# Zero fills moved to Pool, gate-row building moved to the end of the first attention head, and the order of the value matmuls in stick-breaking attention

A Trainium2 kernel in raw Bass, reviewed for correctness before it was run.

## The reference

~~~python
import math
import jax, jax.numpy as jnp
from jax import lax
import numpy as np
D_MODEL = 1024
BATCH = 1
SEQ = 512
DEPTH = 2
EPS = 1e-6
DA_HEADS = 8
DA_QK_DIM = 64
DA_V_DIM = 2 * DA_QK_DIM
DA_WIDTH = DA_HEADS * DA_V_DIM
Q_BLOCK = 128
ML_HEADS = 4
ML_QK_DIM = 128
ML_V_DIM = 256
ML_WIDTH = ML_HEADS * ML_V_DIM
ML_CHUNK = 128
CONV_WIDTH = 4
SG_GROUPS = 8
SG_CHUNK = 128
SG_WIDTH = 2 * D_MODEL
SG_GROUP_DIM = SG_WIDTH // SG_GROUPS
EVEN_SIZES = (
    DA_HEADS * 2 * DA_QK_DIM,
    DA_HEADS * 2 * DA_QK_DIM,
    DA_WIDTH,
    DA_WIDTH,
    2 * ML_HEADS * ML_QK_DIM,
    ML_WIDTH,
    ML_HEADS,
    ML_HEADS,
    ML_WIDTH,
    ML_WIDTH,
)
EVEN_IN = sum(EVEN_SIZES)
ODD_SIZES = (SG_WIDTH, SG_WIDTH, SG_WIDTH)
ODD_IN = sum(ODD_SIZES)
def _split(t, sizes):
    out, off = [], 0
    for n in sizes:
        out.append(t[..., off:off + n])
        off += n
    return out
def rmsnorm(x, g):
    xf = x.astype(jnp.float32)
    y = xf * lax.rsqrt(jnp.mean(xf * xf, axis=-1, keepdims=True) + EPS)
    return (y * g.astype(jnp.float32)).astype(x.dtype)
def causal_dwconv(x, w, b):
    S = x.shape[1]
    xp = jnp.pad(x, ((0, 0), (CONV_WIDTH - 1, 0), (0, 0)))
    return sum(w[j] * xp[:, j:j + S] for j in range(CONV_WIDTH)) + b
def diff_attention(q, k, v, lam):
    B, S = q.shape[:2]
    nb = S // Q_BLOCK
    qb = (q * DA_QK_DIM ** -0.5).reshape(B, nb, Q_BLOCK, DA_HEADS, 2, DA_QK_DIM)
    qb = qb.transpose(1, 0, 3, 4, 2, 5)
    kt = k.transpose(0, 2, 3, 1, 4)
    vt = v.transpose(0, 2, 1, 3)
    k_pos = jnp.arange(S)
    def block(args):
        qi, i = args
        s = jnp.einsum('bhcqd,bhckd->bhcqk', qi, kt).astype(jnp.float32)
        q_pos = i * Q_BLOCK + jnp.arange(Q_BLOCK)
        s = jnp.where(k_pos[None, :] <= q_pos[:, None], s, -jnp.inf)
        p = jax.nn.softmax(s, axis=-1)
        a = p[:, :, 0] - lam * p[:, :, 1]
        return jnp.einsum('bhqk,bhkv->bhqv', a.astype(vt.dtype), vt)
    o = lax.map(block, (qb, jnp.arange(nb)))
    return o.transpose(1, 0, 3, 2, 4).reshape(B, S, DA_HEADS, DA_V_DIM)
def mlstm_chunkwise(q, k, v, i_pre, f_pre):
    B, S, H, dk = q.shape
    dv = v.shape[-1]
    L = ML_CHUNK
    nc = S // L
    f32 = jnp.float32
    def chunks(t):
        t = t.astype(f32).reshape(B, nc, L, H, *t.shape[3:])
        return jnp.moveaxis(t, 3, 1)
    qc = chunks(q) * dk ** -0.5
    kc = chunks(k)
    vc = chunks(v)
    ic = chunks(i_pre)
    lf = jax.nn.log_sigmoid(chunks(f_pre))
    bcum = jnp.cumsum(lf, axis=-1)
    b_last = bcum[..., -1]
    g = b_last[..., None] - bcum + ic
    def step(carry, inp):
        C, n, m = carry
        bl, gs, ks, vs = inp
        m_new = jnp.maximum(bl + m, jnp.max(gs, axis=-1))
        decay = jnp.exp(bl + m - m_new)
        w = jnp.exp(gs - m_new[..., None])
        C_new = decay[..., None, None] * C + jnp.einsum('bhl,bhlk,bhlv->bhkv', w, ks, vs)
        n_new = decay[..., None] * n + jnp.einsum('bhl,bhlk->bhk', w, ks)
        return (C_new, n_new, m_new), (C, n, m)
    init = (jnp.zeros((B, H, dk, dv), f32), jnp.zeros((B, H, dk), f32), jnp.zeros((B, H), f32))
    xs = (jnp.moveaxis(b_last, 2, 0), jnp.moveaxis(g, 2, 0),
          jnp.moveaxis(kc, 2, 0), jnp.moveaxis(vc, 2, 0))
    _, (C_prev, n_prev, m_prev) = lax.scan(step, init, xs)
    C_prev = jnp.moveaxis(C_prev, 0, 2)
    n_prev = jnp.moveaxis(n_prev, 0, 2)
    m_prev = jnp.moveaxis(m_prev, 0, 2)
    causal = jnp.tril(jnp.ones((L, L), dtype=bool))
    log_d = bcum[..., :, None] - bcum[..., None, :] + ic[..., None, :]
    log_d = jnp.where(causal, log_d, -jnp.inf)
    log_inter = bcum + m_prev[..., None]
    m_t = jnp.maximum(log_inter, jnp.max(log_d, axis=-1))
    dmat = jnp.exp(log_d - m_t[..., None])
    inter_w = jnp.exp(log_inter - m_t)
    qk = jnp.einsum('bhctd,bhcsd->bhcts', qc, kc) * dmat
    num = (jnp.einsum('bhcts,bhcsv->bhctv', qk, vc)
           + inter_w[..., None] * jnp.einsum('bhctd,bhcdv->bhctv', qc, C_prev))
    den = jnp.sum(qk, axis=-1) + inter_w * jnp.einsum('bhctd,bhcd->bhct', qc, n_prev)
    h = num / jnp.maximum(jnp.abs(den), jnp.exp(-m_t))[..., None]
    h = jnp.moveaxis(h, 1, 3).reshape(B, S, H, dv)
    return h.astype(q.dtype)
def even_mixer(h, layer, w_in, b_igate, b_fgate, conv_w, conv_b,
               lambda_q1, lambda_k1, lambda_q2, lambda_k2, da_head_g, ml_head_g, w_out):
    B, S, _ = h.shape
    p = jnp.einsum('bsd,de->bse', h, w_in)
    da_q, da_k, da_v, da_z, ml_qk, ml_v, ml_i, ml_f, ml_o, ml_z = _split(p, EVEN_SIZES)
    f32 = jnp.float32
    lam_init = 0.8 - 0.6 * math.exp(-0.3 * layer)
    lam = (jnp.exp(jnp.dot(lambda_q1.astype(f32), lambda_k1.astype(f32)))
           - jnp.exp(jnp.dot(lambda_q2.astype(f32), lambda_k2.astype(f32))) + lam_init)
    o_a = diff_attention(da_q.reshape(B, S, DA_HEADS, 2, DA_QK_DIM),
                         da_k.reshape(B, S, DA_HEADS, 2, DA_QK_DIM),
                         da_v.reshape(B, S, DA_HEADS, DA_V_DIM), lam)
    o_a = rmsnorm(o_a, da_head_g) * (1.0 - lam_init)
    y_a = o_a.reshape(B, S, DA_WIDTH) * jax.nn.silu(da_z)
    qk = jax.nn.silu(causal_dwconv(ml_qk, conv_w, conv_b))
    ml_q, ml_k = _split(qk, (ML_HEADS * ML_QK_DIM, ML_HEADS * ML_QK_DIM))
    hm = mlstm_chunkwise(ml_q.reshape(B, S, ML_HEADS, ML_QK_DIM),
                         ml_k.reshape(B, S, ML_HEADS, ML_QK_DIM),
                         ml_v.reshape(B, S, ML_HEADS, ML_V_DIM),
                         ml_i + b_igate, ml_f + b_fgate)
    hm = hm * jax.nn.sigmoid(ml_o).reshape(B, S, ML_HEADS, ML_V_DIM)
    hm = rmsnorm(hm, ml_head_g)
    y_b = hm.reshape(B, S, ML_WIDTH) * jax.nn.silu(ml_z)
    y = jnp.concatenate([y_a, y_b], axis=-1)
    return jnp.einsum('bse,ed->bsd', y, w_out)
def odd_mixer(h, sg_norm_g, w_in, w_spatial, b_spatial, w_out):
    B, S, _ = h.shape
    nc = S // SG_CHUNK
    p = jnp.einsum('bsd,de->bse', h, w_in)
    u, v, z = _split(p, ODD_SIZES)
    u = jax.nn.gelu(u)
    v = rmsnorm(jax.nn.gelu(v), sg_norm_g)
    vg = v.reshape(B, nc, SG_CHUNK, SG_GROUPS, SG_GROUP_DIM)
    causal = jnp.tril(jnp.ones((SG_CHUNK, SG_CHUNK), dtype=w_spatial.dtype))
    wm = w_spatial * causal
    vs = jnp.einsum('gts,bcsgd->bctgd', wm, vg) + b_spatial.T[None, None, :, :, None]
    y = u * vs.reshape(B, S, SG_WIDTH) * jax.nn.silu(z)
    return jnp.einsum('bse,ed->bsd', y, w_out)
def first_inputs(seed: int = 0) -> dict:
    key = jax.random.key(seed)
    ks = jax.random.split(key, 24)
    f32 = jnp.float32
    def nrm(k, shape, scale):
        return jax.random.normal(k, shape, f32) * scale
    def gain(k, n):
        return 1.0 + 0.05 * jax.random.normal(k, (n,), f32)
    return {
        "x": nrm(ks[0], (BATCH, SEQ, D_MODEL), 1.0),
        "l0_pre_g": gain(ks[1], D_MODEL),
        "l0_w_in": nrm(ks[2], (D_MODEL, EVEN_IN), D_MODEL ** -0.5),
        "l0_b_igate": nrm(ks[3], (ML_HEADS,), 0.1),
        "l0_b_fgate": 3.0 + nrm(ks[4], (ML_HEADS,), 0.5),
        "l0_conv_w": nrm(ks[5], (CONV_WIDTH, 2 * ML_HEADS * ML_QK_DIM), CONV_WIDTH ** -0.5),
        "l0_conv_b": nrm(ks[6], (2 * ML_HEADS * ML_QK_DIM,), 0.02),
        "l0_lambda_q1": nrm(ks[7], (DA_QK_DIM,), 0.1),
        "l0_lambda_k1": nrm(ks[8], (DA_QK_DIM,), 0.1),
        "l0_lambda_q2": nrm(ks[9], (DA_QK_DIM,), 0.1),
        "l0_lambda_k2": nrm(ks[10], (DA_QK_DIM,), 0.1),
        "l0_da_head_g": gain(ks[11], DA_V_DIM),
        "l0_ml_head_g": gain(ks[12], ML_V_DIM),
        "l0_w_out": nrm(ks[13], (DA_WIDTH + ML_WIDTH, D_MODEL), (DA_WIDTH + ML_WIDTH) ** -0.5),
        "l0_post_g": gain(ks[14], D_MODEL),
        "l1_pre_g": gain(ks[15], D_MODEL),
        "l1_w_in": nrm(ks[16], (D_MODEL, ODD_IN), D_MODEL ** -0.5),
        "l1_sg_norm_g": gain(ks[17], SG_WIDTH),
        "l1_w_spatial": nrm(ks[18], (SG_GROUPS, SG_CHUNK, SG_CHUNK), SG_CHUNK ** -0.5),
        "l1_b_spatial": 1.0 + nrm(ks[19], (SG_GROUPS, SG_CHUNK), 0.1),
        "l1_w_out": nrm(ks[20], (SG_WIDTH, D_MODEL), SG_WIDTH ** -0.5),
        "l1_post_g": gain(ks[21], D_MODEL),
    }
def first_block(x, l0_pre_g, l0_w_in, l0_b_igate, l0_b_fgate, l0_conv_w, l0_conv_b,
              l0_lambda_q1, l0_lambda_k1, l0_lambda_q2, l0_lambda_k2, l0_da_head_g,
              l0_ml_head_g, l0_w_out, l0_post_g,
              l1_pre_g, l1_w_in, l1_sg_norm_g, l1_w_spatial, l1_b_spatial, l1_w_out, l1_post_g):
    layers = [
        (l0_pre_g, l0_post_g, (l0_w_in, l0_b_igate, l0_b_fgate, l0_conv_w, l0_conv_b,
                               l0_lambda_q1, l0_lambda_k1, l0_lambda_q2, l0_lambda_k2,
                               l0_da_head_g, l0_ml_head_g, l0_w_out)),
        (l1_pre_g, l1_post_g, (l1_sg_norm_g, l1_w_in, l1_w_spatial, l1_b_spatial, l1_w_out)),
    ]
    h = x
    for l in range(DEPTH):
        pre_g, post_g, params = layers[l]
        hn = rmsnorm(h, pre_g)
        if l % 2 == 0:
            y = even_mixer(hn, l, *params)
        else:
            y = odd_mixer(hn, *params)
        h = h + rmsnorm(y, post_g)
    return h
DEPTH_2 = 1
N_META = 16
CONV_WIDTH_2 = 3
D_CONV = D_MODEL
CONV_GROUPS = 16
SB_HEAD_DIM = 64
SB_HEADS = 16
D_ATTN = SB_HEADS * SB_HEAD_DIM
N_BRANCH = 2
D_IN = 3 * D_CONV + 3 * D_ATTN + N_BRANCH * D_MODEL
D_FF = 2816
RMS_EPS = 1e-6
def rms_norm(x, g):
    xf = x.astype(jnp.float32)
    y = xf * lax.rsqrt(jnp.mean(xf * xf, axis=-1, keepdims=True) + RMS_EPS)
    return (y * g.astype(jnp.float32)).astype(x.dtype)
def causal_dwconv_2(x, w):
    k, c = w.shape
    return lax.conv_general_dilated(
        x, w.reshape(k, 1, c).astype(x.dtype),
        window_strides=(1,), padding=[(k - 1, 0)],
        dimension_numbers=("NWC", "WIO", "NWC"),
        feature_group_count=c)
def stick_breaking_attention(q, k, v):
    seq_len = q.shape[1]
    scale = 1.0 / math.sqrt(q.shape[-1])
    bounds = [(0, N_META)] + [(s, min(s + Q_BLOCK, seq_len))
                              for s in range(N_META, seq_len, Q_BLOCK)]
    outs = []
    for q0, q1 in bounds:
        qb = q[:, q0:q1]
        kb = k[:, :q1]
        vb = v[:, :q1].astype(jnp.float32)
        z = jnp.einsum("bqhd,bkhd->bhqk", qb, kb,
                       preferred_element_type=jnp.float32) * scale
        t_idx = jnp.arange(q0, q1)[:, None]
        s_idx = jnp.arange(q1)[None, :]
        causal = s_idx < t_idx
        log_beta = jax.nn.log_sigmoid(z)
        log_fail = jnp.where(causal, log_beta - z, 0.0)
        survive = lax.cumsum(log_fail, axis=3, reverse=True) - log_fail
        a = jnp.where(causal, jnp.exp(log_beta + survive), 0.0)
        o = jnp.einsum("bhqk,bkhd->bqhd", a, vb)
        outs.append(o.astype(v.dtype))
    return jnp.concatenate(outs, axis=1)
def hybrid_mixer(xn, w_in, conv_w_mix, w_proj_conv, w_proj_attn, b_gate, w_out):
    bsz, seq_len, _ = xn.shape
    h = xn @ w_in
    splits = np.cumsum([D_CONV, D_CONV, D_CONV, D_ATTN, D_ATTN, D_ATTN, D_MODEL])
    b_c, c_c, h_c, q, k, v, g_conv, g_attn = jnp.split(h, list(splits), axis=-1)
    y_conv = b_c * causal_dwconv_2(c_c * h_c, conv_w_mix)
    branch_conv = y_conv @ w_proj_conv
    hd = (bsz, seq_len, SB_HEADS, SB_HEAD_DIM)
    o = stick_breaking_attention(q.reshape(hd), k.reshape(hd), v.reshape(hd))
    branch_attn = o.reshape(bsz, seq_len, D_ATTN) @ w_proj_attn
    gate_conv = jax.nn.sigmoid(g_conv + b_gate[0])
    gate_attn = jax.nn.sigmoid(g_attn + b_gate[1])
    merged = gate_conv * branch_conv + gate_attn * branch_attn
    return merged @ w_out
def conv_gated_mlp(xn, w_up_gate, conv_w_ffn, w_down):
    u, g = jnp.split(xn @ w_up_gate, 2, axis=-1)
    u = causal_dwconv_2(u, conv_w_ffn)
    return (jax.nn.gelu(u) * g) @ w_down
def second_inputs(seed: int = 0) -> dict:
    key = jax.random.key(seed)
    ks = jax.random.split(key, 16)
    f32 = jnp.float32
    def normal(k, shape, scale):
        return jax.random.normal(k, shape, f32) * scale
    def gain(k):
        return 1.0 + normal(k, (DEPTH_2, D_MODEL), 0.05)
    return {
        "x": normal(ks[0], (BATCH, SEQ, D_MODEL), 1.0),
        "meta_tokens": normal(ks[1], (N_META, D_MODEL), 1.0),
        "g_pre_mix": gain(ks[2]),
        "w_in": normal(ks[3], (DEPTH_2, D_MODEL, D_IN), D_MODEL ** -0.5),
        "conv_w_mix": normal(ks[4], (DEPTH_2, CONV_WIDTH_2, D_CONV), CONV_WIDTH_2 ** -0.5),
        "w_proj_conv": normal(ks[5], (DEPTH_2, D_CONV, D_MODEL), D_CONV ** -0.5),
        "w_proj_attn": normal(ks[6], (DEPTH_2, D_ATTN, D_MODEL), D_ATTN ** -0.5),
        "b_gate": normal(ks[7], (DEPTH_2, N_BRANCH, D_MODEL), 0.02),
        "w_out": normal(ks[8], (DEPTH_2, D_MODEL, D_MODEL), D_MODEL ** -0.5),
        "g_post_mix": gain(ks[9]),
        "g_pre_ffn": gain(ks[10]),
        "w_up_gate": normal(ks[11], (DEPTH_2, D_MODEL, 2 * D_FF), D_MODEL ** -0.5),
        "conv_w_ffn": normal(ks[12], (DEPTH_2, CONV_WIDTH_2, D_FF), CONV_WIDTH_2 ** -0.5),
        "w_down": normal(ks[13], (DEPTH_2, D_FF, D_MODEL), D_FF ** -0.5),
        "g_post_ffn": gain(ks[14]),
    }
def second_block(x, meta_tokens, g_pre_mix, w_in, conv_w_mix, w_proj_conv, w_proj_attn,
              b_gate, w_out, g_post_mix, g_pre_ffn, w_up_gate, conv_w_ffn, w_down,
              g_post_ffn):
    bsz = x.shape[0]
    meta = jnp.broadcast_to(meta_tokens[None].astype(x.dtype), (bsz, N_META, D_MODEL))
    h = jnp.concatenate([meta, x], axis=1)
    for layer in range(DEPTH_2):
        mix = hybrid_mixer(rms_norm(h, g_pre_mix[layer]), w_in[layer], conv_w_mix[layer],
                           w_proj_conv[layer], w_proj_attn[layer], b_gate[layer],
                           w_out[layer])
        h = h + rms_norm(mix, g_post_mix[layer])
        ffn = conv_gated_mlp(rms_norm(h, g_pre_ffn[layer]), w_up_gate[layer],
                             conv_w_ffn[layer], w_down[layer])
        h = h + rms_norm(ffn, g_post_ffn[layer])
    return h[:, N_META:, :]
def setup_inputs(seed=0):
    out = dict(first_inputs(seed))
    for name, value in second_inputs(seed + 1).items():
        if name != "x":
            out[name + "_2"] = value
    return out
def reference(
    x, l0_pre_g, l0_w_in, l0_b_igate, l0_b_fgate, l0_conv_w, l0_conv_b, l0_lambda_q1,
    l0_lambda_k1, l0_lambda_q2, l0_lambda_k2, l0_da_head_g, l0_ml_head_g, l0_w_out, l0_post_g,
    l1_pre_g, l1_w_in, l1_sg_norm_g, l1_w_spatial, l1_b_spatial, l1_w_out, l1_post_g,
    meta_tokens_2, g_pre_mix_2, w_in_2, conv_w_mix_2, w_proj_conv_2, w_proj_attn_2, b_gate_2,
    w_out_2, g_post_mix_2, g_pre_ffn_2, w_up_gate_2, conv_w_ffn_2, w_down_2, g_post_ffn_2,
):
    x = first_block(
        x, l0_pre_g, l0_w_in, l0_b_igate, l0_b_fgate, l0_conv_w, l0_conv_b, l0_lambda_q1,
        l0_lambda_k1, l0_lambda_q2, l0_lambda_k2, l0_da_head_g, l0_ml_head_g, l0_w_out,
        l0_post_g, l1_pre_g, l1_w_in, l1_sg_norm_g, l1_w_spatial, l1_b_spatial, l1_w_out,
        l1_post_g,
    )
    return second_block(
        x, meta_tokens_2, g_pre_mix_2, w_in_2, conv_w_mix_2, w_proj_conv_2, w_proj_attn_2,
        b_gate_2, w_out_2, g_post_mix_2, g_pre_ffn_2, w_up_gate_2, conv_w_ffn_2, w_down_2,
        g_post_ffn_2,
    )
_drawn_inputs = setup_inputs
def setup_inputs(seed=0):
    import zlib
    import numpy as np
    out = dict(_drawn_inputs(seed))
    spreads = {}
    factors = {'l0_b_igate': 64.0,
     'l0_conv_b': 3.16,
     'l0_lambda_q2': 5.565,
     'l0_lambda_k2': 27.493,
     'b_gate_2': 8.0,
     'l0_lambda_q1': 64.0,
     'l0_lambda_k1': 64.0}
    for name, (base, spread) in spreads.items():
        noise = np.random.default_rng([zlib.crc32(name.encode()), seed]).standard_normal(out[name].shape)
        drawn = base * np.exp(spread * noise) if base else spread * noise
        out[name] = __import__('jax').numpy.asarray(drawn.astype(out[name].dtype))
    for name, factor in factors.items():
        out[name] = (out[name] * factor).astype(out[name].dtype)
    return out
~~~

## The kernel before

This version passed the check below.

Parts that the change does not touch are left out, as marked.

~~~python
import math
from contextlib import ExitStack
import concourse.bass as bass
from concourse import mybir
ALU = mybir.AluOpType
ACT = mybir.ActivationFunctionType
F32 = mybir.dt.float32
F32R = mybir.dt.float32r
BF16 = mybir.dt.bfloat16
AX_X = mybir.AxisListType.X
P = 128
EPS = 1e-6
MASKED = -1e30
LAM_INIT = 0.8 - 0.6 * math.exp(-0.3 * 0)
NSLOT = 4
WARM = 36
WARM_ROWS = (8, 26, 0, 0)
AHEAD = 3
def weight_slot(const, it, per):
    assert per % NSLOT == 0
    return (const + NSLOT - 1) % NSLOT, const // NSLOT + (per // NSLOT) * it
def need(eng, sem, n):
# ... lines 23 to 43 left out
):
    _, T, D = x.shape
    KD = D // P
    NT = T // P
    NM = meta_tokens_2.shape[0]
    TF = NM + T
    MA = 4
    A0 = NM - MA
    TA = TF - A0
    QD = l0_lambda_q1.shape[0]
    HD = D // (2 * QD)
    HM = l0_b_igate.shape[0]
    KW = l0_conv_w.shape[0]
    KF = w_down_2.shape[1] // P
    HS = D // QD
    KW2 = conv_w_mix_2.shape[1]
    NP = KD
    SG = l1_w_spatial.shape[0]
    GROWS = 32 + HM
    MAP = [slice(c * QD, (c + 1) * QD) for c in range(2)]
# ... lines 64 to 76 left out
    ROWS = [
# ... lines 78 to 94 left out
    N_FIRST_LOADS, N_ROW_LOADS = len(ROWS[0]) + 4 + 2, len(ROWS[1]) + len(ROWS[2])
    with ExitStack() as ctx:
        def sem(name):
            return ctx.enter_context(nc.semaphore(name))
        def sems(stage, names):
            return {n: sem(f"{stage}_{n}") for n in names.split()}
        place = [(nc.sbuf_base + 31) // 32 * 32]
# ... lines 102 to 158 left out
        X = region(2 * KD * TF * 4)
        x_hi = sb(X, "x_hi", [P, KD, TF], F32R)
        x_lo = sb(X, "x_lo", [P, KD, TF], F32R)
        A = region(2 * KD * TA * 4)
        B = region(2 * KD * TA * 4)
        W = region(nc.sbuf_usable_end - place[0] - 64)
# ... lines 165 to 180 left out
        JUNCTION_BYTES = 5 * D * 4
        AT_W = (W[2] - W[0] - JUNCTION_BYTES) // 32 * 32
# ... lines 183 to 240 left out
        VW = 2 * P + 2
# ... lines 242 to 273 left out
        AB = [A[0], A[0], B[2]]
# ... lines 275 to 281 left out
        X_ = again(X)
        c_hi = sb(X_, "c_hi", [P, KD, TA], F32R)
        c_lo = sb(X_, "c_lo", [P, KD, TA], F32R)
        AB = [A[0], A[0], B[2]]
# ... lines 286 to 321 left out
        hl_ms = sb(w_, "hl_ms", [P, 2, MA])
        hl_rs = sb(w_, "hl_rs", [P, 2, MA])
        def bank(name, n=1):
            return ctx.enter_context(nc.psum_tensor(name, [P, n, 512], F32))
        pj = bank("pj", 2)
        zz = bank("zz", 2)
        tr = bank("tr", 2)
        tt, rb = tr[:, 0:1, :], tr[:, 1:2, :]
        oa = bank("oa", 2)
        oo, aux = oa[:, 0:1, :], oa[:, 1:2, :]
        rows_of = {0: (zz, oa, tr, zz), 1: (zz, pj, oa, tr), 2: (oa, zz, pj, tr), 3: (zz, oa, pj, tr), 4: (oa, tr, pj, zz)}
        FIRST_BANKS = [(oa[:, 0, :], pj[:, 0, :]), (oa[:, 1, :], pj[:, 1, :]), (zz[:, 0, :], oa[:, 0, :]),
                       (zz[:, 1, :], zz[:, 0, :])]
        FIRST_UP = [(oa[:, 0, :], pj[:, 0, :]), (oa[:, 1, :], pj[:, 1, :])]
        x_in = [sem(f"x_in{t}") for t in range(NT)]
        raw_in = [sem(f"raw_in{s}") for s in range(NSLOT)]
        hi_done = sem("hi_done")
        lo_done = sem("lo_done")
        tile_done = sem("tile_done")
        act_chain = sem("act_chain")
        dve_chain = sem("dve_chain")
        S = sems("setup", "rows_in first_in meta_in zeros consts ones turned copied lam_step meta_step")
        N = sems("norm", "done summed power1 gained residual squared power2 scaled turned rounded split eps")
        gains_in = [sem(f"gains_in{q}") for q in range(5)]
        G = sems("gates", "copied moved_f step")
        DA = sems("diff", "qhi khi qk v vturned vtok tanh zs scores nmax exp probs turned probsT pv square o mean power "
                          "scaled oturned y yhi ylo")
        ML = sems("mlstm", "conv_in conv silu_t qk v vturned vtok kturned ktok rows spread dmask enm products weights "
                           "update state den num tanh_o h square sums mean power diag spread_r tanh_z zs y yhi "
                           "ylo")
        SV = sems("spatial", "loaded masked turned half gelu sums mean power")
        SU = sems("gating", "gelu tanh z scaled mixed y yhi ylo")
        MX = sems("mix", "half q k v b c x g conv vturned vtok z log w a turned probsT pv o ychi yclo pc "
                         "meta_step ahi alo pa mhi mlo")
        GATE_STEP = {name: i + 1 for i, name in enumerate("f log rows weights turned columns".split())}
        LAM_STEP = {name: i + 1 for i, name in enumerate("dots products exp lam".split())}
        META_STEP = {name: i + 1 for i, name in enumerate(
            "even scores logs weights probs turned probsT values out".split())}
        HL = sems("halo", "step")
        SETUP_META = {name: i + 1 for i, name in enumerate("square power scaled turned rounded split".split())}
        HALO_STEP = {name: i + 1 for i, name in enumerate(
            "part kept whole added turned square1 sum1 mean1 power1 square2 sum2 mean2 power2 split".split())}
        FF = sems("ffn", "half u conv gelu y yhi ylo")
        out_stored = sem("out_stored")
        DIFF_COLS = (0, D, 2 * D, 3 * D)
        MQ, MK, MV, MG = 4 * D, 4 * D + HM * P, 5 * D, 6 * D
        MO = MG + 2 * HM
        MZ = MO + D
        MIX_COLS = (3 * D, 4 * D, 5 * D, 0, D, 2 * D, 6 * D, 7 * D)
        HALF = [slice(0, TA // 2), slice(TA // 2, TA)]
        FULL = [slice(0, TF // 2), slice(TF // 2, TF)]
        HN, FN = TA // 2, TF // 2
        ROUND_O = ((), (), (), (), (0, 1, 2, 3), (4, 5), (6,), ())
# ... lines 375 to 444 left out
        def _(pool):
            for m in (ident, ident_b, mask_le, mask_lt, mask_ge, mask_meta):
                pool.memset(m[:], 0.0)
            zeros = pool.memset(own_head[:], 1.0)
            zeros.then_inc(S["zeros"], 1)
            pool.wait_ge(S["zeros"], 1)
            for m in (ident, ident_b):
                pool.affine_select(out=m[:], in_=m[:], compare_op=ALU.not_equal, fill=1.0, base=0,
# ... lines 453 to 463 left out
            pool.affine_select(out=own_head[:, QD:P], in_=own_head[:, QD:P], compare_op=ALU.is_ge, fill=0.0, base=-NM,
                               pattern=[[0, QD]], channel_multiplier=1).then_inc(S["consts"], 1)
            for r in (1, 2):
                for name, src in ROWS[r]:
                    a = col[name][1]
                    pool.dma_start(vrow[a:a + src.shape[0], r, :], src).then_inc(S["rows_in"], 16)
            pool.dma_start(mt[:, :], meta_tokens_2).then_inc(S["meta_in"], 16)
            pool.dma_start(gmeta[:, :], g_pre_mix_2[0].partition_broadcast(NM)).then_inc(S["meta_in"], 16)
            def power(mean, done, n):
                pool.wait_ge(mean, n)
                pool.tensor_tensor(rstd[:, 0:NT], ms[:, 0:NT], half[:, 0:NT], ALU.pow).then_inc(done, 1)
            eps = Chain(pool, N["eps"])
            def row_power(ready, n, dst, src, done):
                pool.wait_ge(ready, n)
                rows, width = src.shape
                eps(pool.tensor_scalar(src, src, EPS, None, ALU.add))
                pool.tensor_tensor(dst, src, half[0:rows, 0:width], ALU.pow).then_inc(done, 1)
            def power1(q, t):
                row_power(N["summed"], NT * (q - 1) + t + 1, n_rs[:, t:t + 1], n_ms[:, t:t + 1], N["power1"])
            def power2(q, t):
                row_power(N["squared"], NT * q + t + 1, n_rs[:, NT + t:NT + t + 1], n_ms[:, NT + t:NT + t + 1],
                          N["power2"])
            pool.wait_ge(S["ones"], 1)
            for t in range(NT):
                power2(0, t)
            row_power(S["meta_step"], SETUP_META["square"], m_ms[:, 1:2], m_ms[:, 0:1], S["meta_step"])
            with pool.Fori(0, HD) as i:
                power(DA["mean"], DA["power"], i + 1)
            with pool.Fori(0, HM) as i:
                power(ML["mean"], ML["power"], i + 1)
            for t in range(NT):
                power1(1, t)
                power2(1, t)
            pool.wait_ge(tile_done, O_0 + 2 * KD + NSLOT)
            pool.dma_start(wsp[:], l1_w_spatial.rearrange("g t s -> t g s")).then_inc(SV["loaded"], 16)
            pool.dma_start(brow[:], l1_b_spatial.rearrange("(a g) t -> a g t", a=1)).then_inc(SV["loaded"], 16)
            pool.wait_ge(SV["loaded"], 32)
            pool.affine_select(out=wsp[:], in_=wsp[:], compare_op=ALU.is_ge, fill=0.0, base=0,
                               pattern=[[0, SG], [-1, P]], channel_multiplier=1).then_inc(SV["masked"], 1)
            power(SV["mean"], SV["power"], 1)
            power1(2, 0)
            power2(2, 0)
            power1(2, 1)
            power2(2, 1)
            power1(2, 2)
            power1(2, 3)
            power2(2, 2)
            power2(2, 3)
# ... lines 512 to 524 left out
        def _(act):
# ... lines 526 to 553 left out
            def round_row(q, t):
                act.wait_ge(N["turned"], NT * q + t + 1)
                for b in range(2):
                    act.activation(x_hi[:, b * (KD // 2):(b + 1) * (KD // 2), NM + t * P:NM + (t + 1) * P],
                                   rows_of[q][t][:, b, :].rearrange("p (k n) -> p k n", n=P),
                                   ACT.Copy).then_inc(N["rounded"], 1)
            act.dma_start(gains[0][:, 0, :], l0_pre_g.partition_broadcast(P)).then_inc(gains_in[0], 16)
            act.wait_ge(S["ones"], 1)
            act.activation(ms[:], half[:], ACT.Square)
            for t in range(NT):
# ... lines 564 to 568 left out
            for j, v in enumerate((l0_lambda_q1, l0_lambda_k1, l0_lambda_q2, l0_lambda_k2)):
                act.dma_start(lamv[:, j, :], v.rearrange("(a d) -> a d", a=1)).then_inc(S["first_in"], 16)
            round_row(0, 2)
            round_row(0, 3)
            for name, src in ROWS[0]:
                a = col[name][1]
                act.dma_start(vrow[a:a + src.shape[0], 0, :], src).then_inc(S["first_in"], 16)
            for j, v in enumerate((l0_b_igate, l0_b_fgate)):
                act.dma_start(bif[:, j:j + 1], v.rearrange("(d a) -> d a", a=1)).then_inc(S["first_in"], 16)
            split(G_0 + 2)
            act.wait_ge(S["meta_in"], 32)
            act.activation(squares0[0:NM, :], mt[:], ACT.Square, scale=D ** -0.5,
                           accum_out=m_ms[:, 0:1]).then_inc(S["meta_step"], 1)
            split(G_0 + AHEAD)
            finished(G_0)
            act.activation(gate[:], pj[0:2 * HM, 0, :], ACT.Copy).then_inc(G["copied"], 1)
            act.wait_ge(G["copied"], 1)
            act.dma_start(gf[:], gate[HM:2 * HM, :]).then_inc(G["moved_f"], 16)
            act.wait_ge(S["meta_step"], SETUP_META["turned"])
            act.activation(x_hi[:, :, 0:NM], rb[:, 0, 0:KD * NM].rearrange("p (k t) -> p k t", k=KD),
                           ACT.Copy).then_inc(S["meta_step"], 1)
            def gate_steps(b):
                if b == 1:
                    act.wait_ge(G["step"], GATE_STEP["f"])
                    link(act.activation(gt[:], gf[:], ACT.Abs))
                    link(act.activation(gt[:], gt[:], ACT.Exp, scale=-1.0))
                    act.activation(gt[:], gt[:], ACT.Ln, bias=1.0).then_inc(G["step"], 1)
                if b == 3:
                    act.wait_ge(G["step"], GATE_STEP["rows"])
                    for c in range(NT):
                        ch = slice(c * P, (c + 1) * P)
# ... lines 600 to 611 left out
            def square_o(hd):
                act.wait_ge(DA["pv"], (hd + 1) * NT)
                for t in range(NT):
                    at = slice(t * P, (t + 1) * P)
# ... lines 616 to 620 left out
            def head(hd, par, prev=True, prev2=True):
                for b in range(4):
# ... lines 623 to 650 left out
                    if not prev and b == 1:
                        act.wait_ge(S["lam_step"], LAM_STEP["products"])
                        act.activation(lame[:], aux[:, 0, 8:10], ACT.Exp).then_inc(S["lam_step"], 1)
                    if not prev:
                        gate_steps(b)
# ... lines 656 to 698 left out
            square_o(h7)
            act.activation(o_sb[:], oo[:, 0, :], ACT.Copy).then_inc(DA["o"], 1)
            conv_tanh(0)
            conv_tanh(1)
            split(M_0 + 8)
            taken(5)
            act.wait_ge(ML["spread"], 3)
            act.activation(m_enm0[:], oo[:, 0, :], ACT.Exp, scale=-1.0).then_inc(ML["enm"], 1)
            def ml_tail(hd):
                for v in range(2):
# ... lines 709 to 724 left out
            def ml_head(hd):
# ... lines 726 to 751 left out
                ins.then_inc(ML["dmask"], 1)
                act.activation(m_enm[:], oo[:, 0, :], ACT.Exp, scale=-1.0).then_inc(ML["enm"], 1)
                finished(M_0 + 3, hd, 8)
                act.activation(m_vT[:, 1, :], bk(3), ACT.Copy).then_inc(ML["v"], 1)
# ... lines 756 to 1054 left out
        def _(pe):
# ... lines 1056 to 1205 left out
            def times_v(hd, qt, par):
# ... lines 1207 to 1212 left out
                for k in range(qt + 1):
                    ins = pe.matmul(oo[:, 0, qt * P:(qt + 1) * P], paT[:, k, :], vtok[:, par, k, :],
                                    start=(k == 0), stop=(k == qt))
                ins.then_inc(DA["pv"], 1)
            def turn_values(hd):
                pe.wait_ge(DA["v"], hd + 1)
# ... lines 1219 to 1226 left out
            def head(hd, par, prev=True, prev2=True):
                for b in range(4):
                    n = D_0 + b
                    def middle():
# ... lines 1231 to 1234 left out
                        if prev:
                            pe.wait_ge(DA["vtok"], hd)
                            if not prev2:
                                pe.wait_ge(G["step"], GATE_STEP["columns"])
                        else:
                            pe.wait_ge(S["lam_step"], LAM_STEP["exp"])
                        turn_values(hd)
                    if b or prev:
                        if b == 0:
                            need(pe, DA["v"], hd)
                        elif b == 1:
                            if prev:
                                pe.wait_ge(DA["zs"], hd)
                            else:
                                pe.wait_ge(G["copied"], 1)
                        else:
                            pe.wait_ge(DA["qk"], hd * 2 + (b - 1))
# ... lines 1252 to 1266 left out
            head(0, 0, prev=False, prev2=False)
            pe.wait_ge(S["copied"], 1)
            pe.wait_ge(S["meta_step"], SETUP_META["split"])
            head(1, 1, prev2=False)
# ... lines 1271 to 1329 left out
            pe.wait_ge(DA["probsT"], HD * NT)
            pe.matmul(tt[:, 0, :], m_sel0[:], r_iw[:], start=True, stop=True).then_inc(ML["spread"], 1)
            pe.wait_ge(DA["o"], HD)
            pe.matmul(oo[:, 0, :], m_sel0[:], r_mt[:], start=True, stop=True).then_inc(ML["spread"], 1)
            pe.wait_ge(ML["vtok"], 2)
            pe.wait_ge(ML["ktok"], 1)
            pe.wait_ge(ML["dmask"], 1)
            for c, dst in enumerate((zz, tt, oo)):
                if c == 1:
                    pe.wait_ge(ML["weights"], 2)
                if c == 2:
                    pe.wait_ge(ML["enm"], 1)
# ... lines 1342 to 1376 left out
            def ml_head(hd):
# ... lines 1378 to 1396 left out
                pe.wait_ge(ML["rows"], hd + 1)
                pe.matmul(tt[:, 0, :], m_sel[:], r_iw[:], start=True, stop=True).then_inc(ML["spread"], 1)
                pe.matmul(oo[:, 0, :], m_sel[:], r_mt[:], start=True, stop=True).then_inc(ML["spread"], 1)
                pe.matmul(zz[:, 0, :], m_sel[:], r_nm[:], start=True, stop=True)
                for c in range(NT):
# ... lines 1402 to 1416 left out
                pe.wait_ge(ML["vtok"], hd * 2 + 2)
                pe.wait_ge(ML["weights"], hd * 2 + 2)
                pe.wait_ge(ML["enm"], hd + 1)
                for c, dst in enumerate((zz, tt, oo)):
# ... lines 1421 to 1444 left out
            with pe.Fori(1, HM) as i:
                ml_head(i)
            def project(tile0, tiles, q, hi, lo, free, ready, during=None, after=None, at=lambda k: k, tok0=0):
                pairs = rows_of[q]
                turns(tile0, pairs, hi, lo, [at(k) for k in range(NSLOT)], tok0, start=True, before=free, ready=ready,
# ... lines 1450 to 1477 left out
            for g in range(SG):
                ins = pe.transpose(zz[:, g // NT, (g % NT) * P:(g % NT + 1) * P], wsp[:, g, :], ident[:])
            ins.then_inc(SV["turned"], 1)
            for b, dst in enumerate((oo, aux)):
                ins = pe.matmul(dst[:, 0, :], ones[0:1, :], brow[:, b * NT:(b + 1) * NT, :], start=True, stop=True)
            ins.then_inc(SV["turned"], 1)
            def uz(f, i, c, first=False):
                if first:
# ... lines 1486 to 1508 left out
            project(R_0, 2 * KD, 2, s_hi, s_lo, r_free, lambda k: pe.wait_ge(SU["ylo"], k + 1),
                    after=at_point({(2, 2): [lambda: turn_row(2, 0)], (3, 1): [lambda: turn_row(2, 1)]}))
            def halves(n, it, per, half_done, hi, lo, at, width, free, ready=None, middle=None):
                if ready:
                    for hf in range(2):
# ... lines 1514 to 1545 left out
                        pe.matmul(zz[:, c, NM + n:2 * NM + n], s_q[r, par, q0 + P:q0 + 2 * P], s_k[r, par, 0:NM],
                                  start=False, stop=False, skip_group_check=True)
                for c in range(2):
                    ins = pe.matmul(zz[:, c, meta + d * P:meta + n], ident_b[:], mask_lt[:], start=False, stop=True,
                                    skip_group_check=True)
                ins.then_inc(MX["z"], 1)
            def turn_pair(pr, d):
                j = pr * NT + d
                pe.wait_ge(MX["a"], j + 1)
                need(pe, MX["probsT"], j)
                pe.transpose(aux[0:2 * NM, 0, 512 - P:512], s_am[:].rearrange("p c n -> p (c n)"), ident[:])
                for c in range(2):
                    for k in range(d + 1):
                        ins = pe.transpose(tr[:, c, k * P:(k + 1) * P], s_a[:, c, k * P:(k + 1) * P], ident[:])
                ins.then_inc(MX["turned"], 1)
            def pair_values(pr, d, par):
                j, at = pr * NT + d, slice(d * P, (d + 1) * P)
                pe.wait_ge(MX["probsT"], j + 1)
                if d == 0:
                    pe.wait_ge(MX["vtok"], pr + 1)
                    need(pe, MX["o"], pr)
                for k in range(d + 1):
                    for c in range(2):
                        r = slice(c * QD, (c + 1) * QD)
                        pe.matmul(oo[r, 0, at], s_vt[:, par, k, r], s_aT[:, c, k, :], start=(k == 0), stop=False,
                                  skip_group_check=True)
                pe.matmul(oo[:, 0, at], s_vmp[:, par, :], s_aTm[:], start=False, stop=True,
                          skip_group_check=True).then_inc(MX["pv"], 1)
            def first_four(turn_v):
                pe.wait_ge(*x_ready(2, 1))
                for hf in range(2):
                    if hf:
                        pe.wait_ge(*x_ready(2, NT - 1))
                    for t in range(NSLOT):
                        if hf and t >= 2:
                            pe.wait_ge(MX["q" if t == 2 else "v"], 1)
                        at, width = (0, FN) if t in (1, 2) else (A0, HN)
                        part(P_0 + t, FIRST_BANKS[t][hf][:, 0:width], x_hi, x_lo,
                             slice(at + hf * width, at + (hf + 1) * width), tile_done if hf else MX["half"])
                        if hf and t == 3:
                            turn_v()
                        if hf == 0 and t == 2:
                            turn_row(2, 2)
                            turn_row(2, 3)
            def pair(p, par, prev=True, prev2=True, first=False):
                for t in range(8):
                    def free(hf):
                        if first and t == NSLOT:
                            pe.wait_ge(MX["qk"[hf]], 2)
# ... lines 1595 to 1673 left out
            pair_scores(p, 0, 1)
            pe.wait_ge(MX["meta_step"], META_STEP["weights"])
            turn_pair(p - 1, NT - 1)
            branch(2)
# ... lines 1678 to 1750 left out
            def halo_sum(n):
                pe.wait_ge(HL["step"], HALO_STEP[f"square{n + 1}"])
                pe.matmul(oa[:, 0, n * KD * MA:(n + 1) * KD * MA], ones[:], hl_s[:].rearrange("p k t -> p (k t)"),
                          start=True, stop=True, skip_group_check=True).then_inc(HL["step"], 1)
            def w_turn(t):
                if t == 1:
# ... lines 1757 to 1799 left out
        def _(dve):
# ... lines 1801 to 1803 left out
            dve.tensor_copy(ones_r[:], ones[:])
            dve.memset(half[:], -0.5).then_inc(S["ones"], 1)
            def split(n, it=0, per=0):
                slot, _ = weight_slot(n, it, per)
# ... lines 1808 to 1830 left out
            def rest_row(q, t):
                for b in range(2):
                    ks, tok = slice(b * (KD // 2), (b + 1) * (KD // 2)), slice(NM + t * P, NM + (t + 1) * P)
                    dve.wait_ge(N["rounded"], 2 * (NT * q + t) + b + 1)
                    dve.tensor_tensor(x_lo[:, ks, tok], rows_of[q][t][:, b, :].rearrange("p (k n) -> p k n", n=P),
                                      x_hi[:, ks, tok].bitcast(F32), ALU.subtract).then_inc(N["split"], 1)
            def diagonals(hi, lo, done):
                link(dve.tensor_copy(rs_hi[:], rstd[:, 0:NT]))
                link(dve.tensor_tensor(rs_lo[:], rstd[:, 0:NT], rs_hi[:].bitcast(F32), ALU.subtract))
# ... lines 1840 to 1853 left out
            split(G_0 + 2)
            dve.wait_ge(S["meta_in"], 32)
            dve.wait_ge(S["meta_step"], SETUP_META["power"])
            dve.scalar_tensor_tensor(xmeta[:], mt[:], m_ms[:, 1:2], gmeta[:], ALU.mult,
                                     ALU.mult).then_inc(S["meta_step"], 1)
            split(G_0 + AHEAD)
            dve.wait_ge(S["turned"], 1)
            for r, n in enumerate(nrows):
                ins = dve.tensor_copy(cols[r][:], tt[:, 0, r * P:r * P + n])
            ins.then_inc(S["copied"], 1)
            for j in range(2):
                link(dve.tensor_tensor(lamp[:, j, :], lamv[:, 2 * j, :], lamv[:, 2 * j + 1, :], ALU.mult))
            dve.tensor_reduce(lamd[:], lamp[:], AX_X, ALU.add).then_inc(S["lam_step"], 1)
            dve.wait_ge(S["copied"], 1)
            dve.tensor_tensor(sel8[:], ident[0:2 * MA, 0:MA], ident[0:2 * MA, MA:2 * MA], ALU.add)
            rda, ada = col["dag"]
# ... lines 1870 to 1879 left out
            def gate_steps(b):
                if b == 0:
                    dve.wait_ge(G["copied"], 1)
                    dve.tensor_scalar(gi[:], gate[0:HM, :], bif[:, 0:1], None, ALU.add)
                    dve.wait_ge(G["moved_f"], 16)
                    dve.tensor_scalar(gf[:], gf[:], bif[:, 1:2], None, ALU.add).then_inc(G["step"], 1)
                if b == 2:
                    dve.wait_ge(G["step"], GATE_STEP["log"])
                    link(dve.scalar_tensor_tensor(gm[:], gf[:], 0.0, gt[:], ALU.min, ALU.subtract))
                    for c in range(NT):
                        ch = slice(c * P, (c + 1) * P)
                        ins = dve.tensor_tensor_scan(gb[:, ch], gm[:, ch], gm[:, ch], 0.0, ALU.add, ALU.min)
                    link(ins)
                    link(dve.tensor_tensor(ga[:], gi[:], gb[:], ALU.subtract))
                    link(dve.memset(mprev[:], 0.0))
                    for c in range(NT):
                        ch, end = slice(c * P, (c + 1) * P), slice((c + 1) * P - 1, (c + 1) * P)
                        link(dve.tensor_tensor_scan(gm[:, ch], ga[:, ch], ga[:, ch], mprev[:, c:c + 1], ALU.max, ALU.max))
                        link(dve.tensor_tensor(mprev[:, c + 1:c + 2], gb[:, end], gm[:, end], ALU.add))
                    dve.tensor_scalar(g_nm[:], gm[:], -1.0, None, ALU.mult)
                    dve.tensor_tensor(g_mt[:], gb[:], gm[:], ALU.add).then_inc(G["step"], 1)
            def gate_rows(r, row):
                link(dve.memset(r[:].bitcast(F32), 0.0))
                link(dve.tensor_copy(r[0:HM, :], row[:]))
                link(dve.tensor_tensor(r[32:GROWS, :], row[:], r[0:HM, :].bitcast(F32), ALU.subtract))
            def gate_columns():
                dve.wait_ge(G["step"], GATE_STEP["turned"])
                dve.tensor_copy(acol[:], aux[:, 0, 0:NT * HM].rearrange("p (c m) -> p c m", c=NT))
                dve.tensor_copy(wcol[:], aux[:, 0, NT * HM:2 * NT * HM].rearrange("p (c m) -> p c m",
                                                                                  c=NT)).then_inc(G["step"], 1)
            def maxima(hd, qt):
                j, n = hd * NT + qt, (qt + 1) * P
                dve.wait_ge(DA["scores"], j + 1)
                for c in range(2):
                    ins = dve.tensor_reduce(mx[:, c:c + 1], zz[:, c, 0:n], AX_X, ALU.max)
                link(ins)
                dve.tensor_scalar(nmx[:], mx[:], -(QD ** -0.5), None, ALU.mult).then_inc(DA["nmax"], 1)
            def combine(hd, qt):
                j, n = hd * NT + qt, (qt + 1) * P
                dve.wait_ge(DA["exp"], j * 2 + 2)
                link(dve.reciprocal(linv[:], lsum[:]))
                link(dve.tensor_tensor(linl[:], linv[:, 1:2], lam[:], ALU.mult))
                link(dve.tensor_scalar(pr[:, 1, 0:n], pr[:, 1, 0:n], linl[:], None, ALU.mult))
                need(dve, DA["turned"], j)
                dve.scalar_tensor_tensor(pa[:, 0:n], pr[:, 0, 0:n], linv[:, 0:1], pr[:, 1, 0:n], ALU.mult,
                                         ALU.subtract).then_inc(DA["probs"], 1)
            def copy_turned(hd, qt):
                j = hd * NT + qt
                dve.wait_ge(DA["turned"], j + 1)
                need(dve, DA["pv"], j)
                dve.tensor_copy(paT[:, 0:qt + 1, :].rearrange("p a b -> p (a b)"),
# ... lines 1931 to 1948 left out
            def scale_o(hd):
# ... lines 1950 to 1952 left out
                dve.tensor_tensor(blocks, blocks, rstd[:, 0:NT].unsqueeze(2).to_broadcast([P, NT, P]),
                                  ALU.mult).then_inc(DA["scaled"], 1)
            def copy_o_mean(hd, copied=False):
                dve.wait_ge(DA["square"], hd + 1)
                dve.tensor_scalar(ms[:, 0:NT], o_ms[:], 1.0 / P, EPS, ALU.mult, ALU.add).then_inc(DA["mean"], 1)
                if not copied:
                    dve.tensor_copy(o_sb[:], oo[:, 0, :]).then_inc(DA["o"], 1)
            def output(hd, par):
                dve.wait_ge(DA["oturned"], hd + 1)
# ... lines 1962 to 1967 left out
            def head(hd, par, prev=True, prev2=True):
                for b in range(4):
                    if b == 3 and prev2:
                        scale_o(hd - 2)
                    if b > 0 and prev:
                        maxima(hd - 1, b - 1)
                    if b == 3 and prev and not prev2:
                        gate_columns()
                    if b < 2 and prev2:
                        copy_turned(hd - 2, NT - 2 + b)
                    if b >= 2 and prev:
                        copy_turned(hd - 1, b - 2)
                    if b == 0 and prev2:
                        combine(hd - 2, NT - 1)
                    if b > 0 and prev:
                        combine(hd - 1, b - 1)
                    if b == 0 and prev:
                        gate_z(hd - 1, 1 - par)
                    if b == 1:
                        rest_q(hd, par)
                    if b == 2:
                        rest_k(hd, par)
                    split(D_0 + b + AHEAD, hd, 4)
                    if not prev:
                        gate_steps(b)
                    if b < 3 and prev and not prev2:
                        if b == 0:
                            dve.wait_ge(G["step"], GATE_STEP["weights"])
                        gate_rows(*((r_iw, g_iw), (r_mt, g_mt), (r_nm, g_nm))[b])
                    if b == 2 and prev2:
                        copy_o_mean(hd - 2)
                    if b == 3 and prev2:
                        output(hd - 2, par)
                    if b == 3 and prev:
                        maxima(hd - 1, NT - 1)
                    if b == 3 and prev2:
                        rest_output(hd - 2)
                    if b == 3:
                        dve.wait_ge(DA["vturned"], hd + 1)
                        if prev2:
                            dve.wait_ge(DA["pv"], (hd - 1) * NT)
                        dve.tensor_copy(vtok[:, par].rearrange("p a b -> p (a b)"), aux[:, 0, :]).then_inc(DA["vtok"], 1)
            for lo in kl:
                for c in range(2):
                    ins = dve.memset(lo[MAP[1 - c], c, :].bitcast(F32), 0.0)
            link(ins)
            head(0, 0, prev=False, prev2=False)
            dve.wait_ge(S["lam_step"], LAM_STEP["exp"])
            dve.scalar_tensor_tensor(lam[:], lame[:, 0:1], LAM_INIT, lame[:, 1:2], ALU.add,
                                     ALU.subtract).then_inc(S["lam_step"], 1)
            dve.wait_ge(S["lam_step"], LAM_STEP["lam"])
            head(1, 1, prev2=False)
            with dve.Fori(0, HD // 2 - 1) as i:
                link.loop(i, 2 * 4 * 4)
                head(i * 2 + 2, 0)
                head(i * 2 + 3, 1)
            link.done(HD // 2 - 1)
            h6, h7 = HD - 2, HD - 1
            copy_turned(h6, NT - 2)
            combine(h6, NT - 1)
            gate_z(h7, 1)
            split(M_0 + 3)
            dve.memset(m_cvin0[:, :, 0:KW - 1], 0.0)
            dve.memset(m_v0[:, :, 2 * P:VW], 1.0)
            dve.tensor_tensor(m_sel0[:], ident[0:GROWS, 0:1].to_broadcast([GROWS, P]),
                              ident[0:GROWS, 32:33].to_broadcast([GROWS, P]), ALU.add).then_inc(ML["rows"], 1)
            maxima(h7, 0)
            copy_turned(h6, NT - 1)
            combine(h7, 0)
# ... lines 2037 to 2054 left out
            QSCALE = P ** -0.5
# ... lines 2056 to 2082 left out
            def ml_weight_inter(hd, spread):
# ... lines 2084 to 2086 left out
                dve.scalar_tensor_tensor(m_qw[:, 0, :], m_qT[:], 0.5 * QSCALE, tt[:, 0, :], ALU.mult,
                                         ALU.mult).then_inc(ML["weights"], 1)
            def ml_weight_inner(hd, kd):
                dve.wait_ge(ML["products"], hd + 1)
                dve.wait_ge(ML["dmask"], hd + 1)
                dve.scalar_tensor_tensor(m_qw[:, 1, :], zz[:, 1, :], 0.25 * QSCALE,
                                         kd[:, 1].rearrange("p a b -> p (a b)"), ALU.mult,
                                         ALU.mult).then_inc(ML["weights"], 1)
            def ml_keys(hd, src, kd):
                dve.wait_ge(ML["kturned"], hd + 1)
# ... lines 2097 to 2241 left out
            dve.wait_ge(SV["power"], 1)
            dve.wait_ge(SV["turned"], 1)
            dve.tensor_copy(wspT[:].rearrange("p g t -> p (g t)"), zz[:].rearrange("p b n -> p (b n)"))
            dve.wait_ge(SV["turned"], 2)
            dve.tensor_copy(bsp[:, 0:NT, :].rearrange("p g t -> p (g t)"), oo[:, 0, :])
            dve.tensor_copy(bsp[:, NT:SG, :].rearrange("p g t -> p (g t)"), aux[:, 0, :])
# ... lines 2248 to 2299 left out
            def finished(n, it=0, per=0):
                dve.wait_ge(tile_done, n + per * it + NSLOT + 1)
            def weights(pr, d, middle=None, late=None):
                n, j = (d + 1) * P, pr * NT + d
                m = NM + n
# ... lines 2305 to 2325 left out
            def copy_turned(pr, d):
                j = pr * NT + d
                dve.wait_ge(MX["turned"], j + 1)
                need(dve, MX["pv"], j)
                dve.tensor_copy(s_aTm[0:2 * NM, :], aux[0:2 * NM, 0, 512 - P:512])
                dve.tensor_copy(s_aT[:, :, 0:d + 1, :].rearrange("p c a b -> p c (a b)"),
                                tr[:, :, 0:(d + 1) * P]).then_inc(MX["probsT"], 1)
            def copy_o(pr):
                dve.wait_ge(MX["pv"], pr * NT + NT)
                dve.tensor_copy(oT[:, bass.ds(pr, 1), MA:TA], oo[:, 0:1, :]).then_inc(MX["o"], 1)
            def gated(g, f, hf, done, src=None):
                src = pj if src is None else src
                dve.scalar_tensor_tensor(gates[:, g, f, HALF[hf]], gates[:, g, f, HALF[hf]], 1.0, src[:, hf, 0:HN],
                                         ALU.add, ALU.mult).then_inc(done, 1)
            def meta_queries(t):
# ... lines 2341 to 2349 left out
                if t == 3:
                    dve.wait_ge(MX["meta_step"], META_STEP["turned"])
                    dve.tensor_copy(s_mT[:], aux[0:2 * NM, 0, 0:NP * MA]).then_inc(MX["meta_step"], 1)
                if t == 4:
# ... lines 2354 to 2618 left out
_INS = ["x", "l0_pre_g", "l0_w_in", "l0_b_igate", "l0_b_fgate", "l0_conv_w", "l0_conv_b", "l0_lambda_q1",
# ... lines 2620 to 2623 left out
_OUTS = [((1, 512, 1024), "float32")]
def kernel(**inputs):
# ... lines 2626 to 2631 left out
    for name in _INS:
        a = _np.ascontiguousarray(inputs[name])
        arrays[f"in_{name}_dram"] = a
        args.append(nc.dram_tensor(f"in_{name}_dram", a.shape, _mybir.dt.from_np(a.dtype), kind="ExternalInput").ap())
    for i, (shape, dtype) in enumerate(_OUTS):
        dt = _mybir.dt.from_np(_np.dtype(dtype))
        args.append(nc.dram_tensor(f"out_{i}_dram", shape, dt, kind="ExternalOutput").ap())
# ... lines 2639 to 2643 left out
~~~

## The change

The edit takes work off the Vector engine in the opening heads. Pool, idle after the setup norms, now clears the unused halves of `kl` and the three row tensors `r_iw`, `r_mt` and `r_nm`, and reports once on a new semaphore, `S["blank"]`. The `r_mt` and `r_nm` rows are built right after the first head, so head 1 only builds `r_iw`. In `pair_values` the meta-token matmul, which covers all 128 output partitions, now opens the accumulation and the per-map matmuls add to it.

~~~diff
--- before.py
+++ after.py
@@ -339,9 +339,9 @@
         lo_done = sem("lo_done")
         tile_done = sem("tile_done")
         act_chain = sem("act_chain")
         dve_chain = sem("dve_chain")
-        S = sems("setup", "rows_in first_in meta_in zeros consts ones turned copied lam_step meta_step")
+        S = sems("setup", "rows_in first_in meta_in zeros consts ones turned copied lam_step meta_step blank")
         N = sems("norm", "done summed power1 gained residual squared power2 scaled turned rounded split eps")
         gains_in = [sem(f"gains_in{q}") for q in range(5)]
         G = sems("gates", "copied moved_f step")
         DA = sems("diff", "qhi khi qk v vturned vtok tanh zs scores nmax exp probs turned probsT pv square o mean power "
@@ -486,8 +486,14 @@
             pool.wait_ge(S["ones"], 1)
             for t in range(NT):
                 power2(0, t)
             row_power(S["meta_step"], SETUP_META["square"], m_ms[:, 1:2], m_ms[:, 0:1], S["meta_step"])
+            for lo in kl:
+                for c in range(2):
+                    pool.memset(lo[MAP[1 - c], c, :].bitcast(F32), 0.0)
+            for r in (r_iw, r_mt, r_nm):
+                ins = pool.memset(r[:].bitcast(F32), 0.0)
+            ins.then_inc(S["blank"], 1)
             with pool.Fori(0, HD) as i:
                 power(DA["mean"], DA["power"], i + 1)
             with pool.Fori(0, HM) as i:
                 power(ML["mean"], ML["power"], i + 1)
@@ -1563,15 +1569,15 @@
                 pe.wait_ge(MX["probsT"], j + 1)
                 if d == 0:
                     pe.wait_ge(MX["vtok"], pr + 1)
                     need(pe, MX["o"], pr)
+                pe.matmul(oo[:, 0, at], s_vmp[:, par, :], s_aTm[:], start=True, stop=False, skip_group_check=True)
                 for k in range(d + 1):
                     for c in range(2):
                         r = slice(c * QD, (c + 1) * QD)
-                        pe.matmul(oo[r, 0, at], s_vt[:, par, k, r], s_aT[:, c, k, :], start=(k == 0), stop=False,
-                                  skip_group_check=True)
-                pe.matmul(oo[:, 0, at], s_vmp[:, par, :], s_aTm[:], start=False, stop=True,
-                          skip_group_check=True).then_inc(MX["pv"], 1)
+                        ins = pe.matmul(oo[r, 0, at], s_vt[:, par, k, r], s_aT[:, c, k, :], start=False, stop=(k == d),
+                                        skip_group_check=True)
+                ins.then_inc(MX["pv"], 1)
             def first_four(turn_v):
                 pe.wait_ge(*x_ready(2, 1))
                 for hf in range(2):
                     if hf:
@@ -1898,9 +1904,8 @@
                         link(dve.tensor_tensor(mprev[:, c + 1:c + 2], gb[:, end], gm[:, end], ALU.add))
                     dve.tensor_scalar(g_nm[:], gm[:], -1.0, None, ALU.mult)
                     dve.tensor_tensor(g_mt[:], gb[:], gm[:], ALU.add).then_inc(G["step"], 1)
             def gate_rows(r, row):
-                link(dve.memset(r[:].bitcast(F32), 0.0))
                 link(dve.tensor_copy(r[0:HM, :], row[:]))
                 link(dve.tensor_tensor(r[32:GROWS, :], row[:], r[0:HM, :].bitcast(F32), ALU.subtract))
             def gate_columns():
                 dve.wait_ge(G["step"], GATE_STEP["turned"])
@@ -1989,12 +1994,11 @@
                         rest_k(hd, par)
                     split(D_0 + b + AHEAD, hd, 4)
                     if not prev:
                         gate_steps(b)
-                    if b < 3 and prev and not prev2:
-                        if b == 0:
-                            dve.wait_ge(G["step"], GATE_STEP["weights"])
-                        gate_rows(*((r_iw, g_iw), (r_mt, g_mt), (r_nm, g_nm))[b])
+                    if b == 0 and prev and not prev2:
+                        dve.wait_ge(G["step"], GATE_STEP["weights"])
+                        gate_rows(r_iw, g_iw)
                     if b == 2 and prev2:
                         copy_o_mean(hd - 2)
                     if b == 3 and prev2:
                         output(hd - 2, par)
@@ -2006,13 +2010,12 @@
                         dve.wait_ge(DA["vturned"], hd + 1)
                         if prev2:
                             dve.wait_ge(DA["pv"], (hd - 1) * NT)
                         dve.tensor_copy(vtok[:, par].rearrange("p a b -> p (a b)"), aux[:, 0, :]).then_inc(DA["vtok"], 1)
-            for lo in kl:
-                for c in range(2):
-                    ins = dve.memset(lo[MAP[1 - c], c, :].bitcast(F32), 0.0)
-            link(ins)
+            dve.wait_ge(S["blank"], 1)
             head(0, 0, prev=False, prev2=False)
+            gate_rows(r_mt, g_mt)
+            gate_rows(r_nm, g_nm)
             dve.wait_ge(S["lam_step"], LAM_STEP["exp"])
             dve.scalar_tensor_tensor(lam[:], lame[:, 0:1], LAM_INIT, lame[:, 1:2], ALU.add,
                                      ALU.subtract).then_inc(S["lam_step"], 1)
             dve.wait_ge(S["lam_step"], LAM_STEP["lam"])
~~~

## The check

The check is the build for the chip, then a run in the instruction-level simulator with its race detector on. The run must end, and the outputs must be finite and agree with the reference within bounds. The ways it can end:

A. it passes
B. a data race: two accesses to the same memory (SBUF, PSUM or DRAM) that nothing orders, a PSUM bank conflict among them
C. a semaphore race: a wait that different increments can meet, or an increment or clear that is not ordered with a wait and can change what the wait sees
D. deadlock or hang: instructions wait on each other for ever, whether the build finds the cycle, the simulator stops, or the run times out
E. NaN or inf turns up in an output or on the way
F. wrong values: finite, but they differ from the reference by more than the check allows
G. a read of memory that was never written or still holds another tile's data, or an access out of bounds
H. the build refuses the kernel: no space, an operand or instruction that the hardware rules do not allow, or a check of the builder such as low-precision accumulation
I. the chip stops the program with an error

## The review, before the run

**Gate rows after head 0 (least trusted).** `gate_rows(r_mt, g_mt)` now follows `head(0, 0, prev=False, prev2=False)` directly. `g_mt` is written by the same engine in `gate_steps(2)`: `dve.tensor_tensor(g_mt[:], gb[:], gm[:], ALU.add).then_inc(G["step"], 1)`, which brings the count to 3 ("rows").

Before the change, the first `gate_rows` came after `dve.wait_ge(G["step"], GATE_STEP["weights"])`. That wait for 4 also covered `g_mt` and `g_nm`. It now guards only `r_iw`, later, in head 1.

The Trainium skill's VectorE page says program order does not make a same-engine read-after-write safe. This kernel follows that rule: dependent DVE steps go through `link`, and `lam` gets its own wait.

What DVE does between the write and the read:
- `split(D_0 + 3 + AHEAD)`.
- `dve.wait_ge(DA["vturned"], 1)`.
- The unlinked `vtok` copy.

`link.loop(i, 2 * 4 * 4)` counts 32 links for two heads. `maxima` (1) and `combine` (3) over four query tiles already give 16 per head. So `split`, `rest_k` and the others contain no link.

`vturned` comes from PE, which waited on `DA["v"]`, on `qk` 2 (k work that precedes the gate step), and on `lam_step` "exp". None of these needs "rows".

ACT waits for "rows" in its `gate_steps(3)`. DVE would inherit that only if ACT's rounding of tile `D_0+6`, or its v copy, came after that step. Those lines are hidden, but the analogous order puts them earlier.

The `link` inside `gate_rows` waits after the copy has already read `g_mt`. It does protect the second call's read of `g_nm`.

**Pool fills.** `S["blank"]` is incremented once, on the last of the memsets. DVE waits for 1 before head 0, so `rest_k` and the later row copies are ordered. PE inherits that order through the semaphores DVE raises. Relying on the last of several memsets is already the pattern of `S["zeros"]`.

The remaining doubt is storage. `kl` was cleared after DVE's setup work and the rows only in head 1. If either shares bytes with a setup buffer, the earlier Pool write races. The placements are hidden.

**Deadlock.** Pool reaches the fills after the meta `row_power`, whose result DVE already awaits in setup. Nothing before the fills needs head 0. Safe.

**Zeros in the rows.** Only rows 0:4 and 32:36 are overwritten, each once, so rows 4:32 stay zero without the memset in `gate_rows`. Safe.

**`link` counts.** The removed links lie outside the loop body, so the 32 per trip stands. Safe.

**`pair_values`.** The opening matmul has `start=True` over all partitions and the 128 columns of `at`. By the PSUM page it clears bits for the bank in all four quadrants, as the two half-partition starts did together. It then sets bits on exactly the columns that the later `start=False` matmuls add to. Earlier query tiles in the bank are finished and keep their data.

Its operands have the same waits as before: `probsT` for `s_aTm`, `vtok` for `s_vmp`. `MX["pv"]` still rises once per tile, on the last matmul (c=1, k=d), and PE completes in order. `need(dve, MX["pv"], j)` still protects `s_aTm` and `s_aT`. Only the order of the sum changes.

**Dtypes and shapes.** The memsets use the same FP32 views and the same partition starts, 0 and 64. Pool touches SBUF only. Safe.

Chances: A 25, B 64, C 1, D 2, E 1, F 4, G 2, H 1, I 0.

Forecast: B.

## The result

The version failed with a data race.

~~~text
RaceCondition: Single-core race (core 0)
READ(g_mt_119) without proper synchronization with prior op WRITE(g_mt_119) which is DVE instruction #58, but this READ is only synchronized with DVE instructions through #56.
Prior Instruction I-12552 : DVE TensorTensor out=[dt.float32@g_mt_119_set:[[512, 4], [1, 512]]] in=[dt.float32@gb_123_set:[[512, 4], [1, 512]], dt.float32@gm_125_set:[[512, 4], [1, 512]]] op=AluOpType.add  update:S[gates_step]++1
Current Instruction I-12557 : DVE TensorCopy out=[dt.float32r@r_mt_113_set:[[512, 4], [1, 512]]] in=[dt.float32@g_mt_119_set:[[512, 4], [1, 512]]]  update:S[dve_chain]++1
~~~

## The repair

A later version passed the same check. Against the failing version:

~~~diff
--- before.py
+++ after.py
@@ -2007,18 +2007,19 @@
                     if b == 3 and prev2:
                         rest_output(hd - 2)
                     if b == 3:
                         dve.wait_ge(DA["vturned"], hd + 1)
                         if prev2:
                             dve.wait_ge(DA["pv"], (hd - 1) * NT)
                         dve.tensor_copy(vtok[:, par].rearrange("p a b -> p (a b)"), aux[:, 0, :]).then_inc(DA["vtok"], 1)
             dve.wait_ge(S["blank"], 1)
             head(0, 0, prev=False, prev2=False)
+            dve.wait_ge(G["step"], GATE_STEP["rows"])
             gate_rows(r_mt, g_mt)
             gate_rows(r_nm, g_nm)
             dve.wait_ge(S["lam_step"], LAM_STEP["exp"])
             dve.scalar_tensor_tensor(lam[:], lame[:, 0:1], LAM_INIT, lame[:, 1:2], ALU.add,
                                      ALU.subtract).then_inc(S["lam_step"], 1)
             dve.wait_ge(S["lam_step"], LAM_STEP["lam"])
             head(1, 1, prev2=False)
             with dve.Fori(0, HD // 2 - 1) as i:
                 link.loop(i, 2 * 4 * 4)
~~~

## Why

The race is on `g_mt`, inside one engine. DVE writes it in head 0, at b = 2, in `gate_steps`: `dve.tensor_tensor(g_mt[:], gb[:], gm[:], ALU.add).then_inc(G["step"], 1)`. DVE reads it in `gate_rows(r_mt, g_mt)`, which the change placed directly after `head(0, 0, prev=False, prev2=False)`. The first instruction of that call is `link(dve.tensor_copy(r[0:HM, :], row[:]))`, and this is the "Current Instruction" of the message.

The numbers in the message fit the code. The last linked step before the write is `link(dve.tensor_tensor(mprev[:, c + 1:c + 2], gb[:, end], gm[:, end], ALU.add))` at its last chunk. Two unlinked instructions follow it: the one for `g_nm`, then the one for `g_mt`. If `g_mt` is #58, then `g_nm` is #57 and the linked step is #56. That matches "only synchronized with DVE instructions through #56". So from the write to the read DVE met no wait that depends on #57 or #58. The split, the `DA["vturned"]` wait and the `vtok` copy at b = 3 add nothing, and neither does any path through ACT or PE. Matching #56 to the `mprev` step is a count from the printed code; the message does not name it.

At least two things ordered this read before the change, and neither stands before it now. (DVE's wait for `LAM_STEP["lam"]`, raised by a later DVE instruction, also stood ahead of the old calls and now comes after the moved ones.)

- In the passing version the three `gate_rows` calls ran in head 1, after `dve.wait_ge(G["step"], GATE_STEP["weights"])`. That wait is for 4, and the count reaches 4 only after "rows" (3). Now the wait stands in head 1 at b = 0 and covers only `r_iw`. The other two calls come before it in code order.
- `gate_rows` used to open with `link(dve.memset(r[:].bitcast(F32), 0.0))`. That linked step ran after the `g_mt` write and before the copy. By the checker's "through #" counting, waiting for it should also have covered #58. A version that moves the calls but keeps the memset was not run.

The repair adds `dve.wait_ge(G["step"], GATE_STEP["rows"])` between head 0 and the two calls. `GATE_STEP["rows"]` is 3. The first two steps are DVE's on `gf` and ACT's logarithm, and the third is the increment on the `g_mt` write itself. The fourth, "weights", cannot come first, because ACT waits for "rows" before it. So a count of 3 means that #58 has completed, and with it #57, the `g_nm` write that the second call reads. It cannot hang, because the increment it waits for belongs to an instruction DVE issued earlier. It is a true ordering on the producer's own completion, so it cures the fault and does not merely silence the check.

The added wait is the whole repair. The Pool fills, `S["blank"]` and the reordered matmuls in `pair_values` stand unchanged in the version that passed, so none of them caused this failure. The memset stays dropped as well: the added wait supplies the order that its `link` should have given. That run also closes the review's doubt about Pool's earlier writes to `kl` and the row tensors.

The message reports one race only. The `g_nm` read in the second call stands behind the `link` waits of the first, and by the same counting those cover #57.

## On a chip

Harm looks unlikely, though nothing guarantees the order and no chip run is shown. The Trainium skill's VectorE page says that program order does not make a same-engine read-after-write safe, but it measured stale reads between consecutive operations and found that one intervening VectorE operation removed them. Here the code puts at least the `vtok` copy between the write and the read.

## The review in hindsight

The review named the cause and the right letter. The deciding step was to ask what the moved calls had been standing behind: "That wait for 4 also covered `g_mt` and `g_nm`. It now guards only `r_iw`". It then checked each later wait for a dependence on "rows". The count from `link.loop(i, 2 * 4 * 4)`, which showed no `link` in `split` or `rest_k`, closed one way out, and the tool's "through #56" agrees. The path through ACT's rounding was left open because those lines are hidden; the run shows that it gives no order.

There is one real gap. Under "Zeros in the rows" the dropped memset was judged by contents alone: "rows 4:32 stay zero without the memset in `gate_rows`. Safe." The deleted line was a `link(...)`, so it was also a DVE wait placed ahead of the copy. Noticing this would have shown a second lost ordering and made the forecast firmer.

## What to carry to other kernels

When a call is moved earlier on an engine, list every tensor it reads and find the wait that covered each read at the old place. A wait written for one call often covers its neighbours, and it stays behind when they move. When a deleted instruction carried a chain wait, ask what that wait ordered besides its own output. Same-engine order is not enough for a read after a write: give the read a wait on the producer's own increment, as the repair does for `g_mt`, or on that of a later compute instruction of the same engine, or put an explicit drain between them.
